# A change to a kernel

A Trainium2 kernel in Tile. Each change is traced through the code before it is run; then its result is given, and at the end why.

## The inputs

From the reference program:

~~~python
D_MODEL = 1024
BATCH = 1
SEQ = 1024
DEPTH = 2
GRID_W = 64
ROPE_THETA = 10000.0
EPS = 1e-6
HEAD_DIM = 64
BLOCK = 128
WINDOW = 128
A_HEADS = 6
A_KV_HEADS = 2
B_HEADS = 6
B_KV_HEADS = 2
C_HEADS = 4
C_NOPE = 64
C_ROPE = 32
C_V = 64
C_Q_RANK = 192
C_KV_RANK = 128
A_W = A_HEADS * HEAD_DIM
A_KV_W = A_KV_HEADS * HEAD_DIM
B_W = B_HEADS * HEAD_DIM
B_KV_W = B_KV_HEADS * HEAD_DIM
C_W = C_HEADS * C_V
MIX_W = A_W + B_W + C_W
IN_SPLITS = (A_W, A_KV_W, A_KV_W, A_W,
             B_W, B_KV_W, B_KV_W, B_W,
             C_Q_RANK, C_KV_RANK, C_ROPE, C_W)
IN_COLS = 2656
kernel_name = "hybrid_parallel_heads_encoder"
_drawn_inputs = setup_inputs
def setup_inputs(seed: int = 0) -> dict:
    key = jax.random.key(seed)
    ks = jax.random.split(key, 13)
    f32 = jnp.float32
    def nrm(k, shape, scale):
        return jax.random.normal(k, shape, f32) * scale
    return {
        "x": nrm(ks[0], (BATCH, SEQ, D_MODEL), 1.0),
        "norm_g": 1.0 + nrm(ks[1], (DEPTH, D_MODEL), 0.02),
        "w_in": nrm(ks[2], (DEPTH, D_MODEL, IN_COLS), D_MODEL ** -0.5),
        "a_q_norm": 1.0 + nrm(ks[3], (DEPTH, HEAD_DIM), 0.02),
        "a_k_norm": 1.0 + nrm(ks[4], (DEPTH, HEAD_DIM), 0.02),
        "b_sink": nrm(ks[5], (DEPTH, B_HEADS), 0.5),
        "c_q_norm": 1.0 + nrm(ks[6], (DEPTH, C_Q_RANK), 0.02),
        "c_kv_norm": 1.0 + nrm(ks[7], (DEPTH, C_KV_RANK), 0.02),
        "c_w_uq": nrm(ks[8], (DEPTH, C_Q_RANK, C_HEADS * (C_NOPE + C_ROPE)), C_Q_RANK ** -0.5),
        "c_w_ukv": nrm(ks[9], (DEPTH, C_KV_RANK, C_HEADS * (C_NOPE + C_V)), C_KV_RANK ** -0.5),
        "w_out": nrm(ks[10], (DEPTH, MIX_W, D_MODEL), MIX_W ** -0.5),
        "final_g": 1.0 + nrm(ks[11], (D_MODEL,), 0.02),
    }
def setup_inputs(seed=0):
    import zlib
    import numpy as np
    out = dict(_drawn_inputs(seed))
    spreads = {}
    factors = {'norm_g': 8.0,
     'a_q_norm': 8.0,
     'a_k_norm': 8.0,
     'b_sink': 8.0,
     'c_q_norm': 8.0,
     'c_kv_norm': 8.0,
     'final_g': 2.829}
    for name, (base, spread) in spreads.items():
        noise = np.random.default_rng([zlib.crc32(name.encode()), seed]).standard_normal(out[name].shape)
        drawn = base * np.exp(spread * noise) if base else spread * noise
        out[name] = __import__('jax').numpy.asarray(drawn.astype(out[name].dtype))
    for name, factor in factors.items():
        out[name] = (out[name] * factor).astype(out[name].dtype)
    return out
~~~

## The kernel

This version passes the check below. Parts that the changes do not touch are left out, as marked.

~~~python
import itertools
from contextlib import ExitStack
import concourse.bass as bass
import concourse.tile as tile
from concourse import mybir
from concourse._compat import with_exitstack
F32 = mybir.dt.float32
F32R = mybir.dt.float32r
AF = mybir.ActivationFunctionType
ALU = mybir.AluOpType
AX = mybir.AxisListType
PSUM = bass.MemoryType.PSUM
DRAM = bass.MemoryType.DRAM
EPS = 1e-6
POOL_PAT = (1, 0)
PV_CHUNK = 2
WBUFS = 4
WV_ST = 2
TAIL = 2
LATE = 1
YB = 2
WST = 3
MW = 5
SPARE = 4
XTB = 1
QAB = 4
QC = 4
OBUFS = 4
GBUFS = 5
C_AT = (2, 3, 5, 6, 8, 9, 11, 13)
WARM = 12
XBUFS = 6
PV_PRIO = 0
SC_PRIO = 0
T_PRIO = 50
PBUFS = 5
SBANKS = 3
TBANKS = 4
OBANKS = 1
# ... lines 40 to 61 left out
):
    nc = tc.nc
    P = 128
    S, D = x.shape[1], x.shape[2]
    DEPTH = norm_g.shape[0]
    NS = S // P
    ND = D // P
    xin = x[0]
    xout = out[0]
    const = ctx.enter_context(tc.tile_pool(name="const", bufs=1))
    small = ctx.enter_context(tc.tile_pool(name="small", bufs=4))
    dram = ctx.enter_context(tc.tile_pool(name="dram", bufs=1, space=DRAM))
    queue_behind = [None]
    in_order = [False]
    last_pow = [None]
    def after(ins, first):
        tc.add_manual_dep(
            ins,
            first.name,
            mybir.DependencyInfo(mybir.DependencyClass.NoSync, mybir.DependencyReason.DATA),
            reason="order",
        )
        return ins
    def dma(dst, src, eng=None):
        a, b = (t.bitcast(F32) if t.dtype == F32R else t for t in (dst, src))
        ins = (eng or nc.sync).dma_start(a, b)
        if queue_behind[0] is not None and eng is None:
            after(ins.ins, queue_behind[0])
        if in_order[0] and eng is None:
            tc.keep_in_program_order(ins)
        return ins.ins
    pinned = [False]
    class Engine:
        def __init__(self, eng):
            self.eng = eng
        def __getattr__(self, op):
            f = getattr(self.eng, op)
            if not pinned[0]:
                return f
            return lambda *a, **k: tc.keep_in_program_order(f(*a, **k))
    V, G, A, T = Engine(nc.vector), Engine(nc.gpsimd), Engine(nc.scalar), Engine(nc.tensor)
    ident = const.tile([P, P], F32, name="ident")
    dma(ident, c_ident)
    mhalf = const.tile([P, 8], F32, name="mhalf")
    nc.vector.memset(mhalf, -0.5)
    zero = const.tile([P, 1], F32, name="zero")
    nc.vector.memset(zero, 0.0)
    def rstd_of(ss, n, name, w):
        ms = small.tile([P, w], F32, tag=f"ms{w}", name=f"ms_{name}")
        V.tensor_scalar(ms, ss, 1.0 / n, EPS, ALU.mult, ALU.add)
        r = small.tile([P, w], F32, tag=f"rs{w}", name=f"rs_{name}")
        last_pow[0] = G.tensor_tensor(out=r, in0=ms, in1=mhalf[:, 0:w], op=ALU.pow).ins
        return r
    def mm3(ps, parts, first=True, last=True):
        for i, (a, b) in enumerate(parts):
            T.matmul(ps, lhsT=a, rhs=b, start=first and i == 0, stop=last and i == len(parts) - 1)
    x_next = [dram.tile([S, D], F32, name=f"x_{l}") for l in range(DEPTH - 1)]
    sc_c = 96.0 ** -0.5
    class Stage:
        def __init__(self, l):
            self.l = l
            self.ph = ExitStack()
            self.p1 = self.ph.enter_context(tc.tile_pool(name=f"p1_{l}", bufs=1, reuse_waits="tile"))
            self.hTh, self.hTl = [], []
            for i in range(2):
                self.hTh.append(self.p1.tile([P, ND, 512], F32R, name=f"hTh{l}_{i}"))
                self.hTl.append(self.p1.tile([P, ND, 512], F32R, name=f"hTl{l}_{i}"))
            self.wcount = 0
        def open_px(self):
            self.px_ = ExitStack()
            self.px = self.px_.enter_context(tc.tile_pool(name=f"px{self.l}", bufs=2, reuse_waits="tile"))
            self.ng = self.px.tile([P, D], F32, name=f"ng{self.l}", bufs=1)
        def norm(self, st, xt, src, junk):
            ss = small.tile([P, 1], F32, tag="ss1", name=f"ss{self.l}_{st}")
            A.activation(junk, src, AF.Square, accum_out=ss)
            r = rstd_of(ss, D, f"x{self.l}_{st}", 1)
            V.scalar_tensor_tensor(xt, src, r[:, 0:1], self.ng, ALU.mult, ALU.mult)
        def turn(self, st, xt, ps_t):
            hf, c0 = st // 4, (st % 4) * P
            for g in range(2):
                pt = ps_t(f"pt{self.l}_{st}_{g}")
                for j in range(4):
                    T.transpose(
                        pt[:, j * P : (j + 1) * P], xt[:, (g * 4 + j) * P : (g * 4 + j + 1) * P], ident
                    )
                hi = self.hTh[hf][:, g * 4 : g * 4 + 4, c0 : c0 + P]
                lo = self.hTl[hf][:, g * 4 : g * 4 + 4, c0 : c0 + P]
                ptv = pt.rearrange("p (j s) -> p j s", j=4)
                A.copy(hi, ptv)
                V.tensor_sub(lo, ptv, hi.bitcast(F32))
        def load_w(self, pieces, hi_eng=None, pool=None):
            ws = [], [], sum(w for _, w in pieces)
            for _ in self.w_steps(ws, pieces, hi_eng, pool):
                pass
            return ws
        def w_steps(self, ws, pieces, hi_eng=None, pool=None):
            his, los, n = ws
            kt = 4 if n <= 256 else 2
            for k0 in range(0, ND, kt):
                self.wcount += 1
                nm = f"{self.l}_{self.wcount}"
                st_ = self.p1.tile([P, 1024], F32, tag="wst", name=f"wst{nm}", bufs=2)
                if pool is None:
                    hi = self.p1.tile([P, 1024], F32R, tag="wh", name=f"wh{nm}", bufs=WBUFS)
                    lo = self.p1.tile([P, 1024], F32R, tag="wl", name=f"wl{nm}", bufs=WBUFS)
                else:
                    hi = pool.tile([P, kt * n], F32R, tag="wh", name=f"wh{nm}", bufs=ND // kt)
                    lo = pool.tile([P, kt * n], F32R, tag="wl", name=f"wl{nm}", bufs=ND // kt)
                st_ = st_.rearrange("p (k c) -> p k c", k=kt)
                hi, lo = (t.rearrange("p (k c) -> p k c", k=kt) for t in (hi, lo))
                o = 0
                for c, w in pieces:
                    self.last_w = dma(
                        st_[:, :, o : o + w],
                        w_in[self.l, k0 * P : (k0 + kt) * P, c : c + w].rearrange("(k p) c -> p k c", p=P),
                    )
                    o += w
                for k in range(0, kt, kt // 2):
                    ks = slice(k, k + kt // 2)
                    f, h, r = st_[:, ks, :n], hi[:, ks, :n], lo[:, ks, :n]
                    if hi_eng is A:
                        A.copy(h, f)
                    else:
                        G.tensor_scalar(h, f, 1.0, 0.0, ALU.mult, ALU.add)
                    V.tensor_tensor(out=r, in0=f, in1=h.bitcast(F32), op=ALU.subtract)
                his += [hi[:, k, :n] for k in range(kt)]
                los += [lo[:, k, :n] for k in range(kt)]
                yield
        def load_wv(self):
            self.wv = self.load_w([(512, 128), (1536, 128)])
    stage = Stage(0)
    for l in range(DEPTH):
        x_src = xin if l == 0 else x_next[l - 1]
        last = l == DEPTH - 1
        x_dst = xout if last else x_next[l]
        d_gate = dram.tile([P, 8, S], F32, name=f"d_gate{l}")
        d_q = {g: dram.tile([NS, 2, P, 3, P], F32R, name=f"d_q{g}{l}") for g in "abc"}
        d_k = {g: dram.tile([2, P, S], F32R, name=f"d_k{g}{l}") for g in "ab"}
        d_kn = dram.tile([2, 2, P, S], F32R, name=f"d_kn{l}")
        d_k3 = dram.tile([2, 64, S], F32R, name=f"d_k3{l}")
        d_vc = dram.tile([P, NS, 4, P], F32R, name=f"d_vc{l}")
        d_o = dram.tile([P, 8, S], F32, name=f"d_o{l}")
        vp_ = ExitStack()
        vp = vp_.enter_context(tc.tile_pool(name=f"vp{l}", bufs=1, side="right", reuse_waits="tile"))
        vAB = vp.tile([P, NS, 4, P], F32R, name=f"vAB{l}")
        with stage.ph as ph:
            p1 = stage.p1
            load_w = stage.load_w
            hTh, hTl = stage.hTh, stage.hTl
            wk = ph.enter_context(tc.tile_pool(name=f"wk{l}", bufs=2, side="right", reuse_waits="tile"))
            ps1 = ph.enter_context(tc.tile_pool(name=f"ps1_{l}", bufs=4, space=PSUM, reuse_waits="tile"))
            def ps_t(name):
                return ps1.tile([P, 512], F32, tag="T", name=name)
            def ps_o(name):
                return ps1.tile([P, 512], F32, tag="O", name=name)
            rope_b = wk.tile([P, NS, 2, 64], F32, name=f"rope_b{l}", bufs=1)
            rope_c = wk.tile([P, NS, 2, 32], F32, name=f"rope_c{l}", bufs=1)
            g_small = wk.tile([P, 448], F32, name=f"gs{l}", bufs=1)
            def gemm_sc(ws, st, name):
                his, los, n = ws
                hf, c0 = st // 4, (st % 4) * P
                ps = ps_o(name)
                for dt in range(ND):
                    wh, wl = his[dt], los[dt]
                    h, lo = hTh[hf][:, dt, c0 : c0 + P], hTl[hf][:, dt, c0 : c0 + P]
                    mm3(ps[:, :n], [(h, wh), (h, wl), (lo, wh)], dt == 0, dt == ND - 1)
                return ps
            def v_rows(st):
                ps = gemm_sc(stage.wv, st, f"pzv{l}_{st}")
                pv_ = ps[:, 0:256].rearrange("p (h d) -> p h d", d=64)
                A.copy(vAB[:, st, :, 0:64], pv_)
                V.tensor_sub(vAB[:, st, :, 64:128], pv_, vAB[:, st, :, 0:64].bitcast(F32))
            if l == 0:
                stage.open_px()
                warm = ps_o("warm")
                for _ in range(WARM):
                    T.matmul(warm[:, 0:P], lhsT=ident, rhs=ident, start=True, stop=True)
                xts = {}
                def load_x(st):
                    xts[st] = stage.px.tile([P, D], F32, tag="xt", name=f"xt{l}_{st}", bufs=XBUFS)
                    queue_behind[0] = dma(xts[st], x_src[st * P : (st + 1) * P, :])
                pinned[0] = True
                def normed(st):
                    junk = stage.px.tile([P, D], F32, tag="junk", name=f"jk{l}_{st}", bufs=1)
                    stage.norm(st, xts[st], xts[st], junk)
                stage.wv = [], [], 256
                steps = stage.w_steps(stage.wv, [(512, 128), (1536, 128)])
                load_x(0)
                dma(stage.ng, norm_g[l].partition_broadcast(P))
                normed(0)
                next(steps)
                stage.turn(0, xts[0], ps_t)
                load_x(1)
                normed(1)
                next(steps)
                for st in range(2, XBUFS):
                    load_x(st)
                for st in range(1, NS):
                    if st < NS - 1:
                        normed(st + 1)
                    stage.turn(st, xts[st], ps_t)
                    v_rows(st - 1)
                    if st + XBUFS - 1 < NS:
                        load_x(st + XBUFS - 1)
                v_rows(NS - 1)
                pinned[0] = False
                stage.px_.close()
            else:
                for st in range(NS):
                    v_rows(st)
                    if st == LATE:
                        stage.turn(NS - 1, stage.xt, ps_t)
                stage.px_.close()
            pa_ = ExitStack()
            pa = pa_.enter_context(tc.tile_pool(name=f"pa{l}", bufs=1, side="right", reuse_waits="tile"))
            pb_ = ExitStack()
            rope_a = pa.tile([P, NS, 2, 64], F32, name=f"rope_a{l}")
# ... lines 279 to 281 left out
            def qk_out(u, g, st, nk):
                qk_split(qk_turn(u, g, st, nk), g, st, nk)
            def qk_turn(u, g, st, nk):
                pt = ps_t(f"pqk{g}{l}_{st}")
                for j in range(3 + nk):
                    T.transpose(pt[:, j * P : (j + 1) * P], u[:, j * P : (j + 1) * P], ident)
                return pt
            def qk_split(pt, g, st, nk):
                nm = f"{g}{l}_{st}"
                n = 3 + nk
                hi = wk.tile([P, 4, P], F32R, tag="qkh", name=f"qkh{nm}")
                lo = wk.tile([P, 4, P], F32R, tag="qkl", name=f"qkl{nm}")
                ptv = pt.rearrange("p (j s) -> p j s", j=4)[:, 0:n, :]
                A.copy(hi[:, 0:n, :], ptv)
                V.tensor_sub(lo[:, 0:n, :], ptv, hi[:, 0:n, :].bitcast(F32))
                for i, (t, eng) in enumerate(((hi, nc.scalar), (lo, None))):
                    dma(d_q[g][st, i], t[:, 0:3, :], eng)
                    if nk:
                        dma(d_k[g][i, :, st * P : (st + 1) * P], t[:, 3, :], eng)
            ws = load_w([(0, 512)])
            tabs = pa.tile([P, NS, 4, 64], F32, name=f"tabs{l}")
            behind = last_pow[0]
            V.tensor_scalar(g_small[:, 0:64], g_small[:, 0:64], 0.125, None, ALU.mult)
            for i in range(2):
                gq = g_small[:, i * 64 : i * 64 + 64]
                ins = G.tensor_tensor(
                    out=tabs[:, :, 2 * i, :],
                    in0=rope_a[:, :, 0, :],
                    in1=gq.unsqueeze(1).to_broadcast([P, NS, 64]),
                    op=ALU.mult,
                )
                after(ins.ins, behind)
                gv = gq.rearrange("p (h a c) -> p h a c", h=2, a=2)
                for a in range(2):
                    for h in range(2):
                        o = h * 32 + a * 16
                        ins = G.tensor_tensor(
                            out=tabs[:, :, 2 * i + 1, o : o + 16],
                            in0=rope_a[:, :, 1, o : o + 16],
                            in1=gv[:, h, 1 - a, :].unsqueeze(1).to_broadcast([P, NS, 16]),
                            op=ALU.mult,
                        )
                        after(ins.ins, behind)
            dma(rope_b, c_rope_b.rearrange("(n p) t d -> p n t d", p=P))
            dma(rope_c, c_rope_c.rearrange("(n p) t d -> p n t d", p=P))
            late, halves = [], []
            def flush(left):
                while len(late) > left:
                    qk_out(*late.pop(0))
            def add_halves():
                for u, t in halves:
                    V.tensor_add(u, t, u)
                halves.clear()
            pinned[0] = True
            pb = pb_.enter_context(tc.tile_pool(name=f"pb{l}", bufs=1, reuse_waits="tile"))
            ws_b = [], [], 512
            steps = stage.w_steps(ws_b, [(1024, 512)], A, pb)
            for st in range(NS):
                nm = f"{l}_{st}"
                ps = gemm_sc(ws, st, f"pza{nm}")
                old = late.pop(0) if len(late) > 1 else None
                pt = qk_turn(*old) if old else None
                z = wk.tile([P, 512], F32, tag="z", name=f"za{nm}", bufs=3)
                t = wk.tile([P, 512], F32, tag="t", name=f"ta{nm}", bufs=3)
                u = wk.tile([P, 512], F32, tag="u", name=f"ua{nm}", bufs=4)
                A.activation(t, ps, AF.Square, scale=0.125)
                A.copy(z, ps)
                ss = small.tile([P, 8], F32, tag="ss8", name=f"ssa{nm}")
# ... lines 350 to 380 left out
            for st in range(NS):
# ... lines 382 to 385 left out
                z = wk.tile([P, 512], F32, tag="z", name=f"zb{nm}", bufs=3)
# ... lines 387 to 390 left out
                t = wk.tile([P, 512], F32, tag="t", name=f"tb{nm}", bufs=3)
                u = wk.tile([P, 512], F32, tag="u", name=f"ub{nm}", bufs=4)
# ... lines 393 to 407 left out
            with ExitStack() as pc_:
                pc = pc_.enter_context(tc.tile_pool(name=f"pc{l}", bufs=1, side="right", reuse_waits="tile"))
                pg = ph.enter_context(tc.tile_pool(name=f"pg{l}", bufs=1, reuse_waits="tile"))
                gz = ph.enter_context(tc.tile_pool(name=f"gz{l}", bufs=2, reuse_waits="tile"))
                uqh = pc.tile([P, 384], F32R, name=f"uqh{l}")
                uql = pc.tile([P, 384], F32R, name=f"uql{l}")
                uqt = pc.tile([P, 384], F32R, name=f"uqt{l}")
                ukh = pc.tile([P, 512], F32R, name=f"ukh{l}")
                ukl = pc.tile([P, 512], F32R, name=f"ukl{l}")
                for i, parts in ((0, ((0, 0, 128),)), (1, ((0, 128, 64), (64, 128, 64)))):
                    s_ = wk.tile([P, 384], F32, tag="t", name=f"uq{l}_{i}", bufs=3)
# ... lines 419 to 430 left out
                s_ = wk.tile([P, 512], F32, tag="t", name=f"uk{l}", bufs=3)
# ... lines 432 to 438 left out
                cT = [
                    [pc.tile([P, 4, 512], F32R, tag=f"cT{i}", name=f"cT{l}_{i}_{hf}", bufs=1) for i in range(2)]
                    for hf in range(2)
                ]
                def c_latent(st):
                    nm = f"{l}_{st}"
                    ps = gemm_sc(ws, st, f"pzc{nm}")
                    cz = wk.tile([P, 512], F32, tag="z", name=f"cz{nm}", bufs=3)
                    ss = small.tile([P, 2], F32, tag="ss2", name=f"ssc{nm}")
                    jk = pc.tile([P, 192], F32, tag="jkc", name=f"jkc{nm}", bufs=2)
                    A.activation(jk, ps[:, 0:192], AF.Square, scale=192.0 ** -0.5, accum_out=ss[:, 0:1])
                    jk2 = pc.tile([P, 192], F32, tag="jkc", name=f"jkd{nm}", bufs=2)
# ... lines 451 to 468 left out
                    kr = pc.tile([P, 64], F32, tag="kr", name=f"kr{nm}", bufs=2)
# ... lines 470 to 482 left out
                def c_turn(st, cz):
                    nm = f"{l}_{st}"
                    cTh, cTl = cT[st // 4]
                    pt = ps_t(f"pct{nm}")
                    for j in range(4):
                        T.transpose(pt[:, j * P : (j + 1) * P], cz[:, j * P : (j + 1) * P], ident)
                    ptv = pt.rearrange("p (j s) -> p j s", j=4)
                    c0 = (st % 4) * P
                    A.copy(cTh[:, :, c0 : c0 + P], ptv)
                    V.tensor_sub(cTl[:, :, c0 : c0 + P], ptv, cTh[:, :, c0 : c0 + P].bitcast(F32))
                def c_project(st):
# ... lines 494 to 499 left out
                    u = wk.tile([P, 384], F32, tag="u", name=f"uc{nm}", bufs=4)
                    A.activation(u, ps[:, 0:384], AF.Copy, scale=sc_c)
                    t = wk.tile([P, 256], F32, tag="t", name=f"tc{nm}", bufs=3)
# ... lines 503 to 517 left out
                    vt = wk.tile([P, 4, P], F32R, tag="t", name=f"vt{nm}", bufs=3)
# ... lines 519 to 522 left out
                def c_keys(hf):
# ... lines 524 to 527 left out
                    for hp in range(2):
# ... lines 529 to 531 left out
                        hi = wk.tile([P, 512], F32R, tag="qkh", name=f"knh{l}_{hp}_{hf}")
                        lo = wk.tile([P, 512], F32R, tag="qkl", name=f"knl{l}_{hp}_{hf}")
# ... lines 534 to 537 left out
                def gate_units(c0, m0, w, ws):
                    his, los, _ = ws
                    for hf in range(2):
                        for m in range(w // P):
# ... lines 542 to 547 left out
                            g = gz.tile([P, 512], F32, tag="g", name=f"g{l}_{m0 + m}_{hf}")
# ... lines 549 to 571 left out
            pg2 = ph.enter_context(tc.tile_pool(name=f"pg2{l}", bufs=1, reuse_waits="tile"))
# ... lines 573 to 579 left out
        queue_behind[0] = stage.last_w
        with ExitStack() as ph:
            ps2 = wa_.enter_context(tc.tile_pool(name=f"ps2_{l}", bufs=2, space=PSUM, reuse_waits="tile"))
            at = ph.enter_context(tc.tile_pool(name=f"at{l}", bufs=2, reuse_waits="tile"))
            cv = ph.enter_context(tc.tile_pool(name=f"cv{l}", bufs=1, reuse_waits="tile"))
            qg = ph.enter_context(tc.tile_pool(name=f"qg{l}", bufs=4, reuse_waits="tile"))
            ck = ph.enter_context(tc.tile_pool(name=f"ck{l}", bufs=1, reuse_waits="tile"))
            qc = ph.enter_context(tc.tile_pool(name=f"qc{l}", bufs=1, reuse_waits="tile"))
            pk_ = ExitStack()
            pk = pk_.enter_context(tc.tile_pool(name=f"pk{l}", bufs=1, side="right", reuse_waits="tile"))
            pq = pk_.enter_context(tc.tile_pool(name=f"pq{l}", bufs=1, side="right", reuse_waits="tile"))
            tcnt, qcnt = [0], [0]
            def ps_s(name):
                return ps2.tile([P, 512], F32, tag="S", name=name, bufs=SBANKS)
            def ps_t(name):
                return ps2.tile([P, 512], F32, tag="T", name=name, bufs=TBANKS)
            def ps_o(name):
                return ps2.tile([P, 512], F32, tag="O", name=name, bufs=OBANKS)
            def softmax_unit(half, sm, nm):
                nmx = [small.tile([P, 1], F32, tag=f"nmx{c}", name=f"nmx{nm}_{c}") for c in range(2)]
                p = at.tile([P, 1152], F32, tag="p", name=f"p{nm}", bufs=PBUFS)[:, 0:1024]
                for c in range(2):
                    ps = ps_s(f"s{nm}_{c}")
                    half(ps, c)
                    V.tensor_tensor_reduce(
# ... lines 605 to 607 left out
                        -1.0,
                        nmx[0][:, 0:1] if c else 3.0e38,
                        ALU.add,
                        ALU.min,
                        nmx[c],
                    )
                A.activation(p, p, AF.Exp, scale=-1.0, bias=nmx[1][:, 0:1], accum_out=sm)
                return p
            def transposed(p, pth, ptl, g, kts, nm, pool=True):
                for q0 in range(0, kts, 4):
# ... lines 618 to 625 left out
                    if pool and kts == NS and POOL_PAT[tcnt[0] % len(POOL_PAT)] == 1:
                        f = at.tile([P, 4, P], F32, tag="pf", name=f"pf{nm}_{q0}")
                        A.copy(f, ptv)
                        G.tensor_scalar(hi, f, 1.0, 0.0, ALU.mult, ALU.add)
                        G.tensor_tensor(out=lo, in0=f, in1=hi.bitcast(F32), op=ALU.subtract)
                    else:
                        A.copy(hi, ptv)
                        V.tensor_sub(lo, ptv, hi.bitcast(F32))
                    yield 1
            def new_pt(kts, nm):
                n = (kts + 3) // 4
                return (
                    [at.tile([P, 4, 3, P], F32R, tag="pth", name=f"pth{nm}_{i}", bufs=4) for i in range(n)],
                    [at.tile([P, 4, 3, P], F32R, tag="ptl", name=f"ptl{nm}_{i}", bufs=4) for i in range(n)],
                )
            def pv(vs, pth, ptl, ng, nm, done):
                po = ps_o(f"po{nm}")
                n = ng * P
                parts = [(v, t[j // 4][:, j % 4, 0:ng, :]) for j, v in enumerate(vs) for t in (pth, ptl)]
                for i in range(0, len(parts), PV_CHUNK):
                    mm3(po[:, 0:n], parts[i : i + PV_CHUNK], i == 0, i + PV_CHUNK >= len(parts))
                    if i + PV_CHUNK < len(parts):
                        yield
                t = at.tile([64, 384], F32, tag="ohalf", name=f"oh{nm}", bufs=2)
                A.copy(t[:, :n], po[64:128, :n])
                done(po, t)
                yield
            def qstack(g, qt, nm):
                qcnt[0] += 1
                i = qcnt[0] % QAB
                t = (pk if i in (1, 2) else pq).tile([P, 6, P], F32R, tag=f"qst{i}", name=f"qst{nm}")
                t = t.rearrange("p (m a) s -> p m a s", a=2)
                for par, i in ((0, 0), (0, 1), (1, 0), (1, 1)):
                    r0 = 64 * (par ^ i)
                    dma(t[r0 : r0 + 64, :, par, :], d_q[g][qt, i, 64 * par : 64 * par + 64])
                return t
            def divided(gt, sums, n, nm):
                pr = ps_t(f"pr{nm}")
                rc = small.tile([P, 3, 2], F32, tag="rc", name=f"rc{nm}")
                V.reciprocal(rc[:, 0:n, :], sums)
                wide = at.tile([P, 384], F32, tag="rw", name=f"rw{nm}", bufs=1)
                G.tensor_copy(
                    wide[:, 0 : n * P].rearrange("p (m a d) -> p m a d", a=2, d=64),
                    rc[:, 0:n, :].unsqueeze(3).to_broadcast([P, n, 2, 64]),
                )
                for m in range(n):
                    ms = slice(m * P, (m + 1) * P)
                    T.transpose(pr[:, ms], wide[:, ms], ident)
                rb = at.tile([P, 384], F32, tag="rb", name=f"rb{nm}")
                A.copy(rb[:, 0 : n * P], pr[:, 0 : n * P])
                gv = gt.rearrange("p g s -> p (g s)") if len(gt.shape) == 3 else gt
                G.tensor_tensor(out=gv, in0=gv, in1=rb[:, 0 : n * P], op=ALU.mult)
            class Gqa:
                def __init__(self, g, qt, m0):
                    self.g, self.qt, self.m0 = g, qt, m0
                    self.nm = f"{g}{l}_{qt}"
                    self.q = qstack(g, qt, self.nm)
                    self.sm = small.tile([P, 6], F32, tag=f"sm{g}", name=f"sm{self.nm}")
                    self.o = at.tile([P, 3, P], F32, tag="o", name=f"o{self.nm}", bufs=OBUFS)
                def gate(self):
                    self.gt = qg.tile([P, 3, P], F32, tag="gt", name=f"gt{self.nm}", bufs=GBUFS)
                    dma(self.gt, d_gate[:, self.m0 : self.m0 + 3, self.qt * P : (self.qt + 1) * P])
                def head(self, h):
                    return self.q[:, h // 2, h % 2, :]
                def out(self, po, t, kv):
                    tv = t.rearrange("p (g s) -> p g s", g=3)
                    pov = po[:, 0:384].rearrange("p (g s) -> p g s", g=3)
                    for js in ((0, 2), (1,)):
                        h0 = 3 * kv + js[0]
                        r0, m = (h0 % 2) * 64, h0 // 2
                        sl = slice(js[0], js[-1] + 1, 2)
                        V.tensor_add(self.o[r0 : r0 + 64, m : m + len(js), :], pov[0:64, sl, :], tv[:, sl, :])
                def divide(self):
                    divided(self.gt, self.sm.rearrange("p (m a) -> p m a", a=2), 3, self.nm)
                def finish(self):
                    G.tensor_tensor(out=self.o, in0=self.o, in1=self.gt, op=ALU.mult)
                    dma(d_o[:, self.m0 : self.m0 + 3, self.qt * P : (self.qt + 1) * P], self.o)
            def pipeline(units, spare):
                queue = []
                def fill():
                    while queue:
                        with tc.high_priority(PV_PRIO):
                            if next(queue[0], StopIteration) is not StopIteration:
                                return
                        queue.pop(0)
                prev = None
                late = []
                for u in itertools.chain(units, (None,)):
                    if callable(u):
# ... lines 715 to 719 left out
                        continue
                    if u is not None:
                        with tc.high_priority(SC_PRIO):
                            u.scores()
                    fill()
                    queue += late
                    late = []
                    if u is None:
                        for _ in range(SPARE):
                            next(spare, None)
                    if prev is not None:
                        t = prev.turn()
                        while True:
                            with tc.high_priority(T_PRIO):
                                if next(t, None) is None:
                                    break
                            fill()
                        late = [prev.values()]
                    prev = u
                for _ in range(SPARE):
                    next(spare, None)
                queue += late
                while queue:
                    fill()
                for _ in spare:
                    pass
            if True:
                in_order[0] = True
                ks, start = {}, {}
                for g, m0 in (("a", 0), ("b", 3)):
                    start[g] = Gqa(g, 0, m0)
                    for i in range(2):
                        t = pk.tile([P, 2, S], F32R, name=f"k{g}{i}_{l}")
                        for r0 in (0, 64):
                            dma(t[r0 : r0 + 64], d_k[g][i].rearrange("(h d) s -> d h s", h=2))
                        ks[g, i] = t
                sink = pk.tile([P, 6], F32, name=f"sink{l}")
                dma(sink, b_sink[l].partition_broadcast(P))
                mask = pk.tile([P, 384], F32, name=f"mask{l}")
                dma(mask, c_mask)
                class UnitA:
                    def __init__(self, a, kv, g, grp):
                        self.a, self.kv, self.g, self.grp = a, kv, g, grp
                        self.nm = f"{a.nm}_{kv}_{g}"
                    def scores(self):
                        a, kv, h = self.a, self.kv, 3 * self.kv + self.g
                        def half(ps, c):
                            cs = slice(c * 512, (c + 1) * 512)
                            mm3(ps, [(a.head(h), ks["a", 0][:, kv, cs]), (a.head(h), ks["a", 1][:, kv, cs])])
                        self.p = softmax_unit(half, a.sm[:, h : h + 1], self.nm)
                    def turn(self):
                        if self.g == 0:
                            self.grp["pt"] = new_pt(NS, self.nm)
                        return transposed(self.p, *self.grp["pt"], self.g, NS, self.nm)
                    def values(self):
                        kv = self.kv
                        if self.g < 2:
                            return iter(())
                        if kv == 1:
                            self.a.divide()
                        def done(po, t):
                            self.a.out(po, t, kv)
                            if kv == 1:
                                self.a.finish()
                        return pv([vAB[:, j, kv, :] for j in range(NS)], *self.grp["pt"], 3, self.nm, done)
                class UnitB:
                    def __init__(self, b, kv):
                        self.b, self.kv = b, kv
                        self.nm = f"{b.nm}_{kv}"
                        qt = b.qt
                        self.k0, self.k1 = max(qt - 1, 0), min(qt + 2, NS)
                        self.kts = self.k1 - self.k0
                    def scores(self):
                        b, kv, nm, k0, k1 = self.b, self.kv, self.nm, self.k0, self.k1
                        n = self.kts * P
                        mo = (k0 - b.qt + 1) * P
                        mx = small.tile([P, 3], F32, tag="bmx", name=f"bmx{nm}")
                        scs = at.tile([P, 1152], F32, tag="p", name=f"sc{nm}", bufs=PBUFS)
                        scs = [scs[:, g * 384 : (g + 1) * 384] for g in range(3)]
                        for g in range(3):
                            h = 3 * kv + g
                            ps = ps_s(f"s{nm}_{g}")
                            kr_ = slice(k0 * P, k1 * P)
# ... lines 803 to 815 left out
                        nmb = small.tile([P, 3], F32, tag="bnm", name=f"bnm{nm}")
                        V.tensor_tensor(nmb, mx, sk, ALU.max)
                        V.tensor_scalar(nmb, nmb, -1.0, None, ALU.mult)
                        es = small.tile([P, 3], F32, tag="bes", name=f"bes{nm}")
# ... lines 820 to 833 left out
                    def turn(self):
                        self.pt = new_pt(self.kts, self.nm)
                        for g in range(3):
                            yield from transposed(self.scs[g], *self.pt, g, self.kts, f"{self.nm}_{g}")
                    def values(self):
                        if self.kv == 1:
                            self.b.divide()
                        def done(po, t):
                            self.b.out(po, t, self.kv)
                            if self.kv == 1:
                                self.b.finish()
                        vs = [vAB[:, self.k0 + j, 2 + self.kv, :] for j in range(self.kts)]
                        return pv(vs, *self.pt, 3, self.nm, done)
            def ab_done():
                pk_.close()
                vp_.close()
                wa_.oo = wa_.enter_context(tc.tile_pool(name=f"oo{l}", bufs=1, side="right", reuse_waits="tile"))
                wa_.wa = wa_.enter_context(tc.tile_pool(name=f"wa{l}", bufs=1, side="right", reuse_waits="tile"))
# ... lines 852 to 862 left out
            def out_rows(m0, m1, st):
                nm = f"{l}_{st}_{m0}"
                orows[m0, st] = h, lo = [
                    wa_.oo.tile([P, m1 - m0, P], F32R, tag=f"o{t}{m0}", name=f"o{t}{nm}", bufs=1 if m0 else 2)
                    for t in "hl"
                ]
                dma(lo, d_o[:, m0:m1, st * P : (st + 1) * P])
            def out_hl(m0, m1, st):
                if (m0, st) not in orows:
                    out_rows(m0, m1, st)
                h, lo = orows[m0, st]
                A.copy(h, lo.bitcast(F32))
                V.tensor_sub(lo, lo.bitcast(F32), h.bitcast(F32))
            def x_row(st):
                xrows[st] = wa_.wa.tile([P, D], F32, tag="y", name=f"y{l}_{st}", bufs=YB)
                dma(xrows[st], x_src[st * P : (st + 1) * P, :])
            wa_.w = {}
            def load_wo(pool, m, hi_eng=None):
                wa_.w[m] = hi, lo = [pool.tile([P, D], F32R, name=f"wo{t}{l}_{m}") for t in "hl"]
                for c in range(2):
                    cs = slice(c * 512, (c + 1) * 512)
                    st_ = wa_.wa.tile([P, 512], F32, tag="wost", name=f"wost{l}_{m}_{c}", bufs=WST)
                    wo_ins[0] = dma(st_, w_out[l, m * P : (m + 1) * P, cs])
                    if hi_eng is A:
                        A.copy(hi[:, cs], st_)
                    else:
                        G.tensor_scalar(hi[:, cs], st_, 1.0, 0.0, ALU.mult, ALU.add)
                    V.tensor_sub(lo[:, cs], st_, hi[:, cs].bitcast(F32))
            def out_part(st, c, m0, m1):
                if m0 == 0:
                    wa_.ps[st, c] = (ps_o if (2 * st + c) % 4 == 3 else ps_s)(f"pw{l}_{st}_{c}")
                cs = slice(c * 512, (c + 1) * 512)
                for m in range(m0, m1):
                    h, lo = (t[:, m % 6, :] for t in orows[m // 6 * 6, st])
                    wh, wl = (t[:, cs] for t in wa_.w[m])
                    mm3(wa_.ps[st, c], [(h, wh), (h, wl), (lo, wh)], m == 0, m == 7)
                    yield
            wa_.ps = {}
            class KeysC:
                def __init__(self, hp):
                    nm = f"{l}_{hp}"
                    self.k1 = ck.tile([P, 2, S], F32R, tag="k1", name=f"k1_{nm}")
                    self.v = cv.tile([P, NS, 2, P], F32R, tag="vC", name=f"vC{nm}")
                    for r0 in (0, 64):
                        dma(self.k1[r0 : r0 + 64], d_kn[0, hp].rearrange("(h d) s -> d h s", h=2))
                    dma(k2[0:64], d_kn[1, hp].rearrange("(h d) s -> d h s", h=2))
                    if hp == 0:
                        for par in range(2):
                            dma(k2[64:128, par], d_k3[0])
                        G.memset(k3[0:64].bitcast(F32), 0.0)
                        dma(k3[64:128], d_k3[1])
                    dma(self.v, d_vc[:, :, 2 * hp : 2 * hp + 2, :])
            k2 = ck.tile([P, 2, S], F32R, name=f"k2_{l}")
            k3 = ck.tile([P, S], F32R, name=f"k3_{l}")
            class GroupC:
                def __init__(self, ks, hp, q0):
                    self.ks, self.hp = ks, hp
                    self.q0, self.q1 = q0, min(q0 + 3, NS)
                    self.nq = self.q1 - q0
                    self.nm = f"c{l}_{hp}_{q0}"
                    self.n = self.nq * P
                    self.qts = []
                    for qt in range(q0, self.q1):
                        t = qc.tile([P, 2, 2, P], F32R, tag=f"qc{(hp * NS + qt) % QC}", name=f"qc{l}_{hp}_{qt}", bufs=1)
                        for i in range(2):
                            nope = d_q["c"][qt, i, :, hp, :].rearrange("(h d) s -> d h s", h=2)
                            rope = d_q["c"][qt, i, 64 * hp : 64 * hp + 64, 2, :].rearrange("(h d) s -> d h s", h=2)
                            dma(t[64 * i : 64 * i + 64, 0], nope)
                            if i == 0:
                                dma(t[0:64, 1], nope)
                            dma(t[64 + 32 * i : 96 + 32 * i, 1], rope)
                        self.qts.append(t)
                    self.o = at.tile([P, 384], F32, tag="o", name=f"o{self.nm}", bufs=OBUFS)
                    self.sm = small.tile([P, 2, self.nq], F32, tag=f"smc{self.nq}", name=f"sm{self.nm}")
                def gate(self):
                    self.gt = qg.tile([P, 384], F32, tag="gt", name=f"gt{self.nm}", bufs=GBUFS)
                    dma(self.gt[:, 0 : self.n], d_gate[:, 6 + self.hp, self.q0 * P : self.q1 * P])
                def divide(self):
                    divided(self.gt[:, 0 : self.n], self.sm.rearrange("p a g -> p g a"), self.nq, self.nm)
                def finish(self):
                    gt, o = self.gt[:, 0 : self.n], self.o[:, 0 : self.n]
                    G.tensor_tensor(out=o, in0=o, in1=gt, op=ALU.mult)
                    dma(d_o[:, 6 + self.hp, self.q0 * P : self.q1 * P], o)
            class UnitC:
                def __init__(self, c, par, g, grp):
                    self.c, self.par, self.g, self.grp = c, par, g, grp
                    self.tail = c.hp == 1 and 2 - par + 2 * (c.q1 < NS) <= TAIL
                    self.nm = f"{c.nm}_{par}_{g}"
                def scores(self):
                    ks, par, t = self.c.ks, self.par, self.c.qts[self.g]
                    def half(ps, c):
                        cs = slice(c * 512, (c + 1) * 512)
                        stack, mixed = t[:, 0, par, :], t[:, 1, par, :]
                        mm3(ps, [(stack, ks.k1[:, par, cs]), (mixed, k2[:, par, cs]), (mixed, k3[:, cs])])
                    self.p = softmax_unit(half, self.c.sm[:, par, self.g : self.g + 1], self.nm)
                def turn(self):
                    if self.g == 0:
                        self.grp["pt"] = new_pt(NS, self.nm)
                    return transposed(self.p, *self.grp["pt"], self.g, NS, self.nm, not self.tail)
                def values(self):
                    c, par = self.c, self.par
                    if self.g != c.nq - 1:
                        return iter(())
                    if par:
                        c.divide()
                    def done(po, t):
                        n, r0 = c.n, 64 * par
                        V.tensor_add(c.o[r0 : r0 + 64, 0:n], po[0:64, 0:n], t[:, 0:n])
                        if par:
                            c.finish()
                    return pv([c.ks.v[:, j, par, :] for j in range(NS)], *self.grp["pt"], c.nq, self.nm, done)
            def groups_c():
                for hp in range(2):
                    ks = KeysC(hp)
                    for q0 in range(0, NS, 3):
                        c = GroupC(ks, hp, q0)
                        if hp or q0:
                            c.gate()
                        else:
                            c.gate()
                            yield None
                        for par in range(2):
                            grp = {}
                            yield [UnitC(c, par, g, grp) for g in range(c.nq)]
            def units():
                a, b = start["a"], start["b"]
                ahead = Gqa("a", 1, 0), Gqa("b", 1, 3)
                a.gate()
                b.gate()
                cs = groups_c()
                next(cs)
                in_order[0] = False
                for qt in range(NS):
                    if qt:
                        a, b = ahead
                        a.gate()
                        b.gate()
                    for kv in range(2):
                        if kv and 0 < qt < NS - 1:
                            ahead = Gqa("a", qt + 1, 0), Gqa("b", qt + 1, 3)
                        grp = {}
                        for g in range(3):
                            yield UnitA(a, kv, g, grp)
                            if g == 1:
                                yield UnitB(b, kv)
                        if 2 * qt + kv in C_AT:
                            yield from next(cs)
                first = True
                for us in cs:
                    for u in us:
                        yield u
                        if first:
                            yield ab_done
                            first = False
            pipeline(units(), itertools.chain(*(out_part(*sc, 0, MW) for sc in ((0, 0), (0, 1), (1, 0), (1, 1)))))
        queue_behind[0] = None
        if not last:
            stage = Stage(l + 1)
            stage.open_px()
        with ExitStack() as ph:
            ph.enter_context(wa_)
            wb = ph.enter_context(tc.tile_pool(name=f"wb{l}", bufs=1, side="right", reuse_waits="tile"))
            for m in range(MW, 8):
                load_wo(wb, m, A)
            queue_behind[0] = wo_ins[0]
            if last:
                fg = wb.tile([P, D], F32, name="fg", bufs=1)
                dma(fg, final_g.partition_broadcast(P))
            else:
                dma(stage.ng, norm_g[l + 1].partition_broadcast(P))
            for st in range(NS):
                nm = f"{l}_{st}"
# ... lines 1035 to 1041 left out
                if last:
                    ss = small.tile([P, 2], F32, tag="ss2", name=f"ssf{nm}")
                for c in range(2):
                    cs = slice(c * 512, (c + 1) * 512)
                    for _ in out_part(st, c, MW if (st, c) in wa_.ps else 0, 8):
                        pass
                    ps = wa_.ps[st, c]
                    V.tensor_add(y[:, cs], ps, y[:, cs])
                    if last:
                        jk = wb.tile([P, 512], F32, tag="jk", name=f"jkf{nm}_{c}", bufs=2)
                        A.activation(jk, y[:, cs], AF.Square, accum_out=ss[:, c : c + 1])
                        if c == 0:
                            e0 = small.tile([P, 1], F32, tag="e0", name=f"e0{nm}")
                            V.tensor_scalar(e0, ss[:, 0:1], 1.0 / D, EPS, ALU.mult, ALU.add)
                            V.tensor_mul(y[:, cs], y[:, cs], fg[:, cs])
                if last:
                    ms = small.tile([P, 1], F32, tag="ms1", name=f"ms_f{nm}")
                    V.scalar_tensor_tensor(ms, ss[:, 1:2], 1.0 / D, e0, ALU.mult, ALU.add)
                    r = small.tile([P, 1], F32, tag="rs1", name=f"rs_f{nm}")
# ... lines 1061 to 1068 left out
                if not last:
                    xt = stage.px.tile([P, D], F32, tag="xt", name=f"xt{l + 1}_{st}", bufs=XTB)
# ... lines 1071 to 1077 left out
_INS = [
# ... lines 1079 to 1091 left out
_OUTS = [((1, 1024, 1024), "float32")]
# ... lines 1093 to 1095 left out
    def tables(pos, dim):
        e = -np.arange(0, dim, 2, dtype=np.float32) / np.float32(dim)
        inv = (10000.0 ** e.astype(np.float64)).astype(np.float32)
        ang = (pos.astype(np.float32)[:, None] * inv[None, :]).astype(np.float64)
        c, s = np.cos(ang).astype(np.float32), np.sin(ang).astype(np.float32)
        return np.concatenate([c, c], -1), np.concatenate([-s, s], -1)
# ... lines 1102 to 1116 left out
def kernel(**inputs):
# ... lines 1118 to 1126 left out
    for name, a in named:
        arrays[name] = a
        args.append(nc.dram_tensor(name, a.shape, _mybir.dt.from_np(a.dtype), kind="ExternalInput").ap())
    for i, (shape, dtype) in enumerate(_OUTS):
        dt = _mybir.dt.from_np(_np.dtype(dtype))
        args.append(nc.dram_tensor(f"out_{i}_dram", shape, dt, kind="ExternalOutput").ap())
# ... lines 1133 to 1138 left out
~~~

## The check

Each version is built for the chip and then run in the instruction-level simulator with its race detector on. The run must end, and the outputs must be finite and agree with the reference within bounds. A version can fail by a data race, a semaphore race, a deadlock, NaN or inf, wrong values, a read of memory that it has not written, or a refusal by the build. The simulator fills memory that was never written with NaN and refuses most reads of bytes that still belong to an earlier tile. Tile gives a tile its slot at its first write; tiles of one tag take their slots in the order in which the code first writes them, while other ready work may be reordered; a deadlock over slots is found when the kernel is built.

## Change 1, to the kernel above

~~~diff
--- before.py
+++ after.py
@@ -72,7 +72,6 @@
     small = ctx.enter_context(tc.tile_pool(name="small", bufs=4))
     dram = ctx.enter_context(tc.tile_pool(name="dram", bufs=1, space=DRAM))
     queue_behind = [None]
-    in_order = [False]
     last_pow = [None]
     def after(ins, first):
         tc.add_manual_dep(
@@ -87,8 +86,6 @@
         ins = (eng or nc.sync).dma_start(a, b)
         if queue_behind[0] is not None and eng is None:
             after(ins.ins, queue_behind[0])
-        if in_order[0] and eng is None:
-            tc.keep_in_program_order(ins)
         return ins.ins
     pinned = [False]
     class Engine:
@@ -154,7 +151,7 @@
             for _ in self.w_steps(ws, pieces, hi_eng, pool):
                 pass
             return ws
-        def w_steps(self, ws, pieces, hi_eng=None, pool=None):
+        def w_steps(self, ws, pieces, hi_eng=None, pool=None, lo_engs=(0, 0)):
             his, los, n = ws
             kt = 4 if n <= 256 else 2
             for k0 in range(0, ND, kt):
@@ -183,7 +180,7 @@
                         A.copy(h, f)
                     else:
                         G.tensor_scalar(h, f, 1.0, 0.0, ALU.mult, ALU.add)
-                    V.tensor_tensor(out=r, in0=f, in1=h.bitcast(F32), op=ALU.subtract)
+                    (V, G)[lo_engs[k > 0]].tensor_tensor(out=r, in0=f, in1=h.bitcast(F32), op=ALU.subtract)
                 his += [hi[:, k, :n] for k in range(kt)]
                 los += [lo[:, k, :n] for k in range(kt)]
                 yield
@@ -245,7 +242,7 @@
                     junk = stage.px.tile([P, D], F32, tag="junk", name=f"jk{l}_{st}", bufs=1)
                     stage.norm(st, xts[st], xts[st], junk)
                 stage.wv = [], [], 256
-                steps = stage.w_steps(stage.wv, [(512, 128), (1536, 128)])
+                steps = stage.w_steps(stage.wv, [(512, 128), (1536, 128)], lo_engs=(0, 1))
                 load_x(0)
                 dma(stage.ng, norm_g[l].partition_broadcast(P))
                 normed(0)
@@ -256,14 +253,21 @@
                 next(steps)
                 for st in range(2, XBUFS):
                     load_x(st)
+                normed(2)
+                ws_a0 = [], [], 512
+                steps = stage.w_steps(ws_a0, [(0, 512)], lo_engs=(0, 1))
                 for st in range(1, NS):
-                    if st < NS - 1:
-                        normed(st + 1)
                     stage.turn(st, xts[st], ps_t)
+                    if st < NS - 2:
+                        normed(st + 2)
                     v_rows(st - 1)
                     if st + XBUFS - 1 < NS:
                         load_x(st + XBUFS - 1)
+                    if st in (4, 6):
+                        next(steps)
                 v_rows(NS - 1)
+                for _ in steps:
+                    pass
                 pinned[0] = False
                 stage.px_.close()
             else:
@@ -298,7 +302,7 @@
                     dma(d_q[g][st, i], t[:, 0:3, :], eng)
                     if nk:
                         dma(d_k[g][i, :, st * P : (st + 1) * P], t[:, 3, :], eng)
-            ws = load_w([(0, 512)])
+            ws = load_w([(0, 512)]) if l else ws_a0
             tabs = pa.tile([P, NS, 4, 64], F32, name=f"tabs{l}")
             behind = last_pow[0]
             V.tensor_scalar(g_small[:, 0:64], g_small[:, 0:64], 0.125, None, ALU.mult)
@@ -657,8 +661,8 @@
                 t = t.rearrange("p (m a) s -> p m a s", a=2)
                 for par, i in ((0, 0), (0, 1), (1, 0), (1, 1)):
                     r0 = 64 * (par ^ i)
-                    dma(t[r0 : r0 + 64, :, par, :], d_q[g][qt, i, 64 * par : 64 * par + 64])
-                return t
+                    ins = dma(t[r0 : r0 + 64, :, par, :], d_q[g][qt, i, 64 * par : 64 * par + 64])
+                return t, ins
             def divided(gt, sums, n, nm):
                 pr = ps_t(f"pr{nm}")
                 rc = small.tile([P, 3, 2], F32, tag="rc", name=f"rc{nm}")
@@ -679,7 +683,7 @@
                 def __init__(self, g, qt, m0):
                     self.g, self.qt, self.m0 = g, qt, m0
                     self.nm = f"{g}{l}_{qt}"
-                    self.q = qstack(g, qt, self.nm)
+                    self.q, self.loaded = qstack(g, qt, self.nm)
                     self.sm = small.tile([P, 6], F32, tag=f"sm{g}", name=f"sm{self.nm}")
                     self.o = at.tile([P, 3, P], F32, tag="o", name=f"o{self.nm}", bufs=OBUFS)
                 def gate(self):
@@ -744,7 +748,6 @@
                 for _ in spare:
                     pass
             if True:
-                in_order[0] = True
                 ks, start = {}, {}
                 for g, m0 in (("a", 0), ("b", 3)):
                     start[g] = Gqa(g, 0, m0)
@@ -985,21 +988,22 @@
                             grp = {}
                             yield [UnitC(c, par, g, grp) for g in range(c.nq)]
             def units():
-                a, b = start["a"], start["b"]
-                ahead = Gqa("a", 1, 0), Gqa("b", 1, 3)
-                a.gate()
-                b.gate()
+                start["a"].gate()
+                start["b"].gate()
+                second = Gqa("a", 1, 0), Gqa("b", 1, 3)
+                kept = queue_behind[0]
+                queue_behind[0] = second[1].loaded
                 cs = groups_c()
                 next(cs)
-                in_order[0] = False
+                queue_behind[0] = kept
                 for qt in range(NS):
-                    if qt:
-                        a, b = ahead
+                    if qt == 0:
+                        a, b = start["a"], start["b"]
+                    else:
+                        a, b = second if qt == 1 else (Gqa("a", qt, 0), Gqa("b", qt, 3))
                         a.gate()
                         b.gate()
                     for kv in range(2):
-                        if kv and 0 < qt < NS - 1:
-                            ahead = Gqa("a", qt + 1, 0), Gqa("b", qt + 1, 3)
                         grp = {}
                         for g in range(3):
                             yield UnitA(a, kv, g, grp)
~~~

### Trace

**Step 1. The hunks in order.**
- `in_order` and its `keep_in_program_order` on DMAs go. Sync DMAs of the attention phase lose that pin.
- `w_steps` gets `lo_engs`. The subtract that writes `wl` goes to V or G by `k > 0`.
- `stage.wv` uses `lo_engs=(0, 1)`.
- Layer 0 prologue: `normed(2)` comes early and `normed(st + 2)` follows `turn(st)`. `ws_a0` is loaded by a generator stepped at st 4 and 6 and drained after `v_rows(NS - 1)`. Tags: `xt`, `junk`, `ss1`, `ms1`, `rs1`, `wst`, `wh`, `wl`.
- `ws` is `ws_a0` for layer 0.
- `qstack` also returns its last DMA, kept as `self.loaded`.
- `units()`: the gates of qt 0 precede the qt 1 stacks, C loads queue behind `second[1].loaded`, and stacks for qt >= 2 are made at the start of their own qt. Tags: `qst0..3`, `gt`, `qc`, `k1`, `vC`.

**Step 2. Names and arity.** `ws_a0 = [], [], 512` is the triple that `his, los, n = ws` unpacks. It exists only on the `l == 0` path, and `if l else ws_a0` reads it only there. `qstack` is called in the printed code only by `Gqa.__init__`, which now unpacks two values. `dma` returns `ins.ins`, and `after` uses `first.name`, the same kind of object that `last_w` holds. The removed `in_order` has no printed reader left.

**Step 3. The new G subtract.** For n = 256, kt = 4 and k takes 0, 2; for n = 512, kt = 2 and k takes 0, 1. `lo_engs[k > 0]` indexes with False or True, giving V then G. Operands are `st_`, `hi`, `lo`, all SBUF. The Trainium skill bars GpSimd from PSUM, and none is here. `transposed` already has G writing an F32R `lo` by the same op. G reads `h` that G just wrote: both cover the same partitions, so each Q7 core reads its own 16, and Tile tracks that dependency besides. The other lo half still comes from V, so slices `[0, kt/2)` and `[kt/2, kt)` are both written once. The float32 difference is the same formula.

**Step 4. Are xts loaded and normalised before turning?** Before the loop: loads 0..5, norms 0, 1, 2.
- st=1: turn 1, norm 3, `v_rows(0)`, load 6.
- st=2: turn 2, norm 4, load 7.
- st=4: turn 4, norm 6 (loaded at st=1), then a weight step.
- st=5: turn 5, norm 7 (loaded at st=2).
- st=6: `st < 6` is false, no norm; weight step.
- st=7: turn 7, `v_rows(6)`; then `v_rows(7)`.

Every tile is normalised once, before its turn. Six `xt` slots: load 6 takes xt0's, whose last reader `turn(0)` is earlier; load 7 takes xt1's after `turn(1)`. Neither waits on something later.

**Step 5. Small tiles in the new look-ahead.** Each `ss1`, `ms1`, `rs1` is consumed inside its own `norm` call: A square, V scale, G pow, V multiply. Running two rows ahead retains only `xt`, not these. `junk` has one slot, rewritten only by A in pinned order. No shortage appears.

**Step 6. Do six `wh`/`wl` tiles fit WBUFS = 4?** wv yields tiles 1, 2, each holding four k-slices, live until `v_rows(7)`. `ws_a0` yields four tiles, 3..6. Steps at st 4 and 6 write tiles 3 and 4 into the free slots. Tiles 5 and 6 need the slots of 1 and 2. If a third `next(steps)` sat inside the loop, pinned G would wait for a PE read coming later; but the condition is `st in (4, 6)`, and the remaining two steps follow `v_rows(NS - 1)`. At that point all readers of wv precede them on T, and the `hTh`, `hTl` that those readers need are already produced by A and V. No circular wait. All four steps run, giving 8 slices for `gemm_sc`.

**Step 7. `wst` with two slots.** Step tiles: wv 1, 2, then 3, 4, 5, 6. Tile 3 waits for G and V on tile 1, both before `turn(0)`. Tile 5 waits for tile 3's readers, emitted at st=4. Its DMA is behind `load_x(7)`, which waits for `turn(1)`. Pinned G at st=4: pow 6, the step's copies and its subtract, then pow 7 at st=5. The step waits for a DMA that does not need pow 7. Closed.

**Step 8. Leaving the prologue.** `last_pow` is row 7's pow; `tabs` ops are placed after it with no opposing edge. `px` closes after the weight generator drains, and its tiles are unused later in the layer. Pool `p1` holds the same tags, widths and bufs, so no space is added. Lines 279-281 are left out.

**Step 9. Sync DMAs without the pin.** Which waits did the pin supply? It was an order on the issuing queue. The Trainium skill says DMAs on one queue do not complete in order, so data safety had to come from semaphores on tracked tiles. Those remain: `d_q`, `d_k`, `d_gate` are Tile tiles, written and read through tracked accesses; `k2` rewritten for hp=1 is tracked against `scores` of hp=0.

**Step 10. Query stacks.** `qcnt` gives start a to 1, start b to 2, second a to 3, second b to 0. For qt=2 the tags are 1 and 2; for qt=3, 3 and 0; at qt=7 again 3 and 0. The qst1 load for qt=2 must await the scores of qt=0. Can it be emitted before them? It is emitted on pulling the first unit of qt=2; the pipeline has then already called `scores()` on every unit of qt 0 and 1. Stacks have no other reader. The old code made them half a qt earlier, so the new spot is looser. Each (g, qt) is created exactly once.

**Step 11. `gt` slots, GBUFS = 5.** First writes: a0, b0, c0, a1, b1, then a2, b2 on the slots of a0, b0. The order is unchanged; `finish` of qt=0 is emitted during qt=1, before these gates. The second C group comes at index 5, after `a2`, `b2`, on c0's slot or another freed one; its order matches the former one too. `o` gets its slot in `out` or `done`, so creating Gqa later does not move its first write.

**Step 12. Could the new `queue_behind` make a cycle?** C loads run after `second[1].loaded`, a first write to qst0 that depends on phase 1 data and space and on `last_w`. The a1 gate follows c0's gate in tag order, still after that load. Nothing on that path needs a C tile. `kept` is restored before the first unit. `k3`'s memset is on G and carries no such edge.

**Step 13. Weighing.** No fault was found. The riskiest new access is the write of `wh`/`wl` tiles 5 and 6 over wv's slots, closed by `for _ in steps: pass` standing after `v_rows(NS - 1)`. Next is the free DMA order, held by tile dependencies. The remaining doubt is the builder's scheduling with the pin removed and the left-out lines of `kernel`, `scores` and `ab_done`. The forecast is a pass.

Verdict before the run: it passes the check (chance of passing: 86 in 100).

### Result

The version passed the check.

## Why change 1 passed

A near version deadlocked:

~~~text
DeadlockException: Deadlock detected!
Tile wh0_5_493 (needed by I-496, InstTensorScalarPtr from kernel.py::98) is waiting for a slot of tag 'wh' of pool 'p1_0' (bufs=4); all of that tag's slots are held by wh0_1_129, wh0_2_162, wh0_3_387, wh0_4_444.
Tile wst0_7_683 (needed by I-686, InstDMACopy from kernel.py::86) is waiting for a slot of tag 'wst' of pool 'p1_0' (bufs=2); all of that tag's slots are held by wst0_5_492, wst0_6_541.
If the tiles on a line above must be live at the same time, raise bufs= for their tag or give some of them another tag.
  line 1135, in kernel: with _tile.TileContext(nc, schedule_with_timeline_sim=True) as tc:
~~~

From that version to this one:

~~~diff
--- before.py
+++ after.py
@@ -264,7 +264,9 @@
                     if st + XBUFS - 1 < NS:
                         load_x(st + XBUFS - 1)
-                    if st > 3:
+                    if st in (4, 6):
                         next(steps)
                 v_rows(NS - 1)
+                for _ in steps:
+                    pass
                 pinned[0] = False
                 stage.px_.close()
~~~

The place most easily broken is the reuse of tag `wh` (and `wl`) while G, V, A and T are pinned. `stage.wv` holds tiles 1 and 2 until `v_rows(NS - 1)` reads them; `ws_a0` needs tiles 3 to 6, and `WBUFS` is 4. With `if st in (4, 6):` only tiles 3 and 4 are written inside the loop. Tiles 5 and 6 come from `for _ in steps:` after `v_rows(NS - 1)`, so every reader of tiles 1 and 2 precedes them in program order.

The near version stepped on `if st > 3:`, at st = 4, 5, 6 and 7. Its third step, at st = 6, asks for `wh0_5_493` while `wh0_1_129`, `wh0_2_162`, `wh0_3_387` and `wh0_4_444` hold the four slots, as the message says. The likely cycle: G's write waits for tile 1's slot; V's subtract of that step waits for G; `turn(7)`'s `V.tensor_sub` is pinned behind it; and the `v_rows(7)` matmuls, the last readers of tile 1, need that result. The `wst0_7_683` line is probably a consequence, since `wst` tiles 5 and 6 cannot be released.

The deciding rule is Tile's slot rule, as given under "The check" and shown by the message, together with the code's pinning.

The trace in hindsight. Step 6 decided it: it counted six tiles on four slots, named the hypothetical third `next(steps)` inside the loop as the stall, and closed it with the drain after `v_rows(NS - 1)`. The near run confirms exactly that.

One detail in step 12 is false: `second[1].loaded`, "a first write to qst0", is the last of the four DMAs that `qstack` issues into that tile, because `ins` is overwritten on each trip. The absence of a cycle stands.

The pass settles the build and simulator doubts of step 13 about DMAs without the pin, and the left-out lines of `kernel`, `scores` and `ab_done`. Step 8 left lines unread. Chip behaviour was not run.

To carry over. When a later weight load is moved into a pinned loop, count the live tiles of its tag trip by trip, and check that each write needing a reused slot stands after the last read of the old tile on the pinned engines.
